# A change to a kernel

A Trainium2 kernel in raw Bass. Each change is traced through the code before it is run; then its result is given, and at the end why.

## The inputs

From the reference program:

~~~python
D_MODEL = 1024
BATCH = 1
SEQ = 512
DEPTH = 1
DEC_BATCH = 8
DEC_SEQ = 1
PAST_LEN = 256
PAGE_SIZE = 128
HEAD_DIM = 64
H_FOX = 8
H_NSA = 8
H_KV = 2
GQA_GROUP = H_NSA // H_KV
W_FOX = H_FOX * HEAD_DIM
W_NSA = H_NSA * HEAD_DIM
W_KV = H_KV * HEAD_DIM
D_FF = 2816
CMP_STRIDE = 16
CMP_LEN = 32
CMP_RATIO = CMP_LEN // CMP_STRIDE
CMP_HIDDEN = HEAD_DIM
SLC_LEN = 64
SLC_TOPN = 16
WINDOW = 512
ROPE_THETA = 10000.0
Q_BLOCK = 128
EPS = 1e-6
NEG = -1e30
FORCE_SCORE = 1e4
N_PAGES = PAST_LEN // PAGE_SIZE
N_POOL = (5 * DEC_BATCH * N_PAGES + 3) // 4
WIN_BUF = min(WINDOW, PAST_LEN)
IN_SPLITS = (W_FOX, W_FOX, W_FOX, H_FOX, W_NSA, 6 * W_KV, 3 * H_NSA)
IN_COLS = W_FOX * 3 + H_FOX + W_NSA + 6 * W_KV + 3 * H_NSA
kernel_name = 'hymba_fox_nsa_macaron_decode_step'
~~~

The reference program's inputs, by name, type and shape:

~~~text
x_prompt: float32 [1, 512, 1024]
x_sample: float32 [8, 1, 1024]
cache_fox_kv: float32 [1, 20, 128, 2, 8, 64]
cache_fox_logf: float32 [1, 20, 128, 8]
cache_nsa_kv: float32 [1, 20, 128, 4, 2, 64]
state_nsa_win_kv: float32 [1, 8, 256, 2, 2, 64]
page_table: int32 [8, 2]
g_ffn1_pre: float32 [1, 1024]
w_ffn1_gate: float32 [1, 1024, 2816]
w_ffn1_up: float32 [1, 1024, 2816]
w_ffn1_down: float32 [1, 2816, 1024]
g_ffn1_post: float32 [1, 1024]
g_mix_pre: float32 [1, 1024]
w_in: float32 [1, 1024, 2848]
b_fox_f: float32 [1, 8]
w_cmpk_1: float32 [1, 2048, 64]
w_cmpk_2: float32 [1, 64, 64]
pe_cmpk: float32 [1, 32, 64]
w_cmpv_1: float32 [1, 2048, 64]
w_cmpv_2: float32 [1, 64, 64]
pe_cmpv: float32 [1, 32, 64]
g_fox_out: float32 [1, 512]
g_nsa_out: float32 [1, 512]
w_out: float32 [1, 1024, 1024]
g_mix_post: float32 [1, 1024]
g_ffn2_pre: float32 [1, 1024]
w_ffn2_gate: float32 [1, 1024, 2816]
w_ffn2_up: float32 [1, 1024, 2816]
w_ffn2_down: float32 [1, 2816, 1024]
g_ffn2_post: float32 [1, 1024]
~~~

## The kernel

This version passes the check below. Parts that the changes do not touch are left out, as marked.

~~~python
from contextlib import ExitStack
import numpy as np
import concourse.bass as bass
from concourse import mybir
F32 = mybir.dt.float32
F32R = mybir.dt.float32r
BF16 = mybir.dt.bfloat16
I32 = mybir.dt.int32
ALU = mybir.AluOpType
ACT = mybir.ActivationFunctionType
AX = mybir.AxisListType
P = 128
D_MODEL, SEQ, DEC, PAST, PAGE = 1024, 512, 8, 256, 128
TOK = SEQ + DEC
HALF = TOK // 2
DH, HF, HN, HKV = 64, 8, 8, 2
D_FF = 2816
CMP_STRIDE, CMP_LEN = 16, 32
THETA, EPS, NEG = 10000.0, 1e-6, -1e30
KT = D_MODEL // P
FT = D_FF // P
QT = SEQ // P
SCALE = DH ** -0.5
GROUPS = (12, 10)
NPG = PAST // PAGE
NPAGE = DEC * NPG
N_POOL = (5 * NPAGE + 3) // 4
NEWK = PAST + 1
N_CMP = (SEQ - CMP_LEN) // CMP_STRIDE + 1
N_CMP_S = (PAST - CMP_LEN) // CMP_STRIDE + 1
XLEN = SEQ + DEC * PAST + CMP_LEN
N_WIN = (XLEN - CMP_LEN) // CMP_STRIDE + 1
KCMP = NEWK + N_CMP_S
ROWS = DEC * HF
WARM = (17, 8)
HSQ_PE = 4
KF_ORDER = (0, 4, 1, 5, 2, 6, 3, 7)
AT_HIDDEN_K, AT_HIDDEN, AT_CMP_KV, AT_CMP_SCORES, AT_CMP_BACK = 8, 9, 13, 14, 21
X_GROUPS = ((0, 4), (4, 12), (12, 21))
GATHER_ACT = {3: (0, 0, 6), 4: (1, 0, 3), 5: (1, 3, 3), 6: (1, 6, 2), 7: (0, 6, 2)}
# ... lines 41 to 51 stand in the diff
GELU = (0.044715, -1.5957691216057308)
GUESTS = (AT_HIDDEN_K, AT_HIDDEN, AT_CMP_KV, AT_CMP_SCORES, AT_CMP_BACK, AT_PICK, AT_FOX_KEYS, AT_NSA_KEYS, AT_TURN, AT_VALUES,
          AT_DECODED)
TILES = (["fg"] + ["fq"] * 4 + ["fk"] * 4 + ["fv"] * 4
         + ["nq"] * 4 + ["cmpk", "slck", "wink", "cmpv", "slcv", "winv"])
NPROJ = len(TILES)
ROPED = ("nq", "cmpk", "slck", "wink")
AUXED = ROPED + ("fg", "fv", "slcv", "winv")
TURNED = ("fg", "fv", "slcv", "winv")
STACKED = ("fq", "nq", "fk", "slck", "wink")
STORED = {5 + n: ("fox", n) for n in range(8)}
STORED.update({17: ("nsa", 0), 20: ("nsa", 1), 18: ("nsa", 2), 21: ("nsa", 3), 19: ("win", 0), 22: ("win", 1)})
CONSTS = [("ident", P), ("ones", P), ("rot", P), ("cos", TOK), ("sin", TOK), ("cmask", P), ("cok", P),
          ("pick", 4 * ROWS), ("is_h", HF), ("is_b", DEC), ("is_kv", HKV), ("eps", 2),
          ("causal", P), ("sel", HF * P)]
GAINS = ["ffn1_pre", "ffn1_post", "mix_pre", "out", "mix_post", "ffn2_pre", "ffn2_post"]
FFN_ITEMS = 2 * FT + 2 * 2 * KT
IT_PROJ = FFN_ITEMS
IT_OUT = IT_PROJ + NPROJ
IT_F2 = IT_OUT + KT
N_ITEMS = IT_F2 + FFN_ITEMS
FFN_STEPS = FFN_ITEMS // 2
def const_columns():
    at, out = 0, {}
    for name, n in CONSTS:
        out[name] = (at, at + n)
        at += n
    return out, at
def ffn_phases():
    out, n, gates = [], 0, 0
    for g, size in enumerate(GROUPS):
        out.append(("gu", g, size, n, gates))
        out.append(("down", g, KT, n + size, gates + size))
        n += size + KT
        gates += size
    return out
def transfers():
    out, k = [], 0
    for f in (1, 2):
        part = []
        for kind, g, size, _, gates in ffn_phases():
            part += [(f"gu{f}", gates + m, 2) if kind == "gu" else (f"down{f}{g}", m, 2) for m in range(size)]
        if f == 1:
            part += [("in", 2 * m, min(2, NPROJ - 2 * m)) for m in range((NPROJ + 1) // 2)]
            part += [("out", 2 * m, 2) for m in range(KT // 2)]
        for name, idx, n in part:
            out.append((name, idx, k, n))
            k += n
    return out
def of_kind(j, kinds):
# ... lines 102 to 107 stand in the diff
        steps += [((t, 0, 3, 0),), ((t, 0, 0, 0), (t, 0, 2, 1)), ((t, 0, 1, 0), (t + 1, 0, 1, 2)),
                  ((t + 1, 0, 3, 0),), ((t + 1, 0, 0, 0), (t + 1, 0, 2, 1))]
    for t in range(4, 8):
        steps += [((t, 0, 3, 0),), ((t, 0, 0, 0), (t, 0, 2, 1)), ((t, 0, 1, 0), (t, 1, 1, 2)),
                  ((t, 1, 3, 0),), ((t, 1, 0, 0), (t, 1, 2, 1))]
    return steps
STEPS = attention_steps()
PAIRS = len(STEPS)
FOX_STEPS = 10
def head(t, j):
    return 2 * (t % 4) + j
def pairs_until(t):
    return max(m for m, parts in enumerate(STEPS) if any(p[0] == t for p in parts)) + 1
def begins(m, s):
    t = STEPS[m][s][0]
    return not any(p[0] == t for parts in STEPS[:m] for p in parts) and all(p[0] != t for p in STEPS[m][:s])
def ends(m, s):
    t = STEPS[m][s][0]
    return pairs_until(t) == m + 1 and all(p[0] != t for p in STEPS[m][s + 1:])
def row_at(m, j, s):
    return 2 * sum(len(parts) for parts in STEPS[:m]) + j * len(STEPS[m]) + s
class Step:
    def __init__(self, phase, par, m=None, i=None):
        self.kind, self.g, self.size, before, gates = phase
        self.number, self.i, self.par = m, i, par
        self.m = m if i is None else i * 2 + (2 + par)
        self.M = self.m + before
        self.gate = self.m + gates
        self.offset = before + 2 + par
def run_ffn(eng, body):
    for phase in ffn_phases():
# ... lines 139 to 146 left out
def layer_kernel(nc, I, O):
    with ExitStack() as ctx:
        made = {}
        def sem(name):
            if name not in made:
                made[name] = ctx.enter_context(nc.semaphore(name))
            return made[name]
        two_halves = {"0": KT, "a": 2 * KT, "o": KT, "b": 2 * KT, "c": 2 * KT}
        halved, once = {"a": (KT - 1,), "b": (KT - 2, KT - 1), "c": (KT - 1,)}, {"0": 1, "a": 2, "b": 2, "c": 2}
        last_halved = {s: KT + len(tiles) for s, tiles in halved.items()}
# ... lines 157 to 159 left out
        signals = {"xhi": stages("0aob", two_halves), "xlo": stages("0aob", two_halves),
# ... lines 161 to 163 left out
                   "mixed": {**stages("ab", two_halves), "c": KT}, "mixed_pool": {"c": KT}, "acc": {s: KT - len(tiles) for s, tiles in halved.items()},
                   "last_out": {s: 2 * len(tiles) for s, tiles in halved.items()},
                   "half_done": {s: len(tiles) for s, tiles in halved.items()},
# ... lines 167 to 199 left out
        cumb = fixed.put("cumb", [P, SEQ], BF16)
        blank = fixed.put("blank", [P, P], BF16)
# ... lines 202 to 219 left out
        WH = dense.put("WH", [P, 2, KT * P], F32R)
        WL = dense.put("WL", [P, 2, KT * P], F32R)
# ... lines 222 to 320 left out
        ps = ctx.enter_context(nc.psum_tensor("ps", [P, 8, 512], F32))
# ... lines 322 to 343 left out
        for d, (_, _, k, n) in enumerate(dmas):
# ... lines 345 to 348 left out
        def item_width(k):
# ... lines 350 to 352 left out
            for kind, g, size, before, _ in ffn_phases():
# ... lines 354 to 372 left out
        def splitter(eng, part):
            def write(k, par, slot, count, j, width):
# ... lines 375 to 379 left out
                if border(k) == 2:
                    if part == "hi":
                        eng.wait_ge(sem("w_raw_third"), 16 * (1 + (k > IT_F2)))
                        nc.scalar.copy(hi, RAWE[:, :]).then_inc(w_hi, 1)
# ... lines 384 to 387 left out
                if part == "hi":
                    if isinstance(k, int) and k == 0:
                        eng.wait_ge(sem("w_raw_first"), 16)
                    else:
                        eng.wait_ge(w_raw[slot], count)
                    nc.scalar.copy(hi[:, 0:width], RAW[:, slot, j, 0:width]).then_inc(w_hi, 1)
# ... lines 394 to 401 left out
            def behind(f, s, e):
# ... lines 403 to 407 left out
                slot, count, j = raw_behind(f, s, e)
                width = (KT if s.kind == "gu" else GROUPS[s.g] // 2) * P
                write(s.M * 2 + (IT_F[f] + 2 + e), (IT_F[f] + e) % 2, slot, count, j, width)
# ... lines 411 to 426 left out
        def scale_p(eng, tensor_scalar, u, s):
            m, j = u // 2, u % 2
            t, br, i, at_block = STEPS[m][s]
# ... lines 430 to 437 left out
        def scaled_count(name, u):
            return sum(scaled_by(i, v % 2) == name for v in range(u + 1) for _, _, i, _ in STEPS[v // 2])
        def turn_out(eng, copy, w, name):
            eng.wait_ge(sem("att_turned"), w + 1)
            if w >= PT_SLOTS:
                eng.wait_ge(sem("att_pv"), (w - PT_SLOTS) // 2 + 1)
            copy(PTS[:, w % PT_SLOTS, :, :],
                 ps[:, 4 + w % 2, :].rearrange("p (a n) -> p a n", n=P)).then_inc(sem(name), 1)
        def gathered(n, group, first, count, odd):
            a, b = X_GROUPS[group]
            seg = PAGE // CMP_STRIDE
            src = view(X[0:64, 0, :, :, :], (2 * a + n) * PAGE + 2 * first + odd,
                       [[2, count], [X_PAGES * 2 * PAGE, HKV], [2 * PAGE, b - a], [CMP_STRIDE, seg]])
            dst = XV if n else XK[first // X_FAR]
            return view(dst[64 * odd:64 * odd + 64, first % X_FAR if n == 0 else first:, :], a * seg,
                        [[HKV * N_SEG, count], [N_SEG, HKV], [seg, b - a], [1, seg]]), src
# ... lines 454 to 464 left out
        def _(sp):
# ... lines 466 to 469 left out
            def stream(first, count):
                for d in range(first, first + count):
# ... lines 472 to 485 left out
            def third_item(k):
                name, idx, _, _ = dmas[where[k][0]]
                sp.dma_start(RAWE[:, :], one_of(name, idx, 0)).then_inc(sem("w_raw_third"), 16)
            def stream_ffn(f, skip):
                for phase in ffn_phases():
                    kind, g, size, before, _ = phase
# ... lines 492 to 494 left out
                    name, idx, k, _ = dmas[first + 2]
# ... lines 496 to 509 left out
            name, idx, _, _ = dmas[0]
# ... lines 511 to 600 left out
        def _(act):
# ... lines 602 to 691 left out
            def ffn(f, s):
                def body(st):
# ... lines 694 to 706 left out
                    if st.kind == "gu":
                        act.wait_ge(sem("hid"), since("hid", f, st.gate + 1))
                        nc.scalar.copy(row(UH, st.m), HT[:, st.par, :]).then_inc(sem("hid_hi"), 1)
# ... lines 710 to 718 left out
            def stacks(j):
# ... lines 720 to 729 left out
                if kind == "fk":
                    nc.scalar.copy(KXF[:, t, :], src[:, 0:SEQ])
                else:
                    for g in range(HKV):
                        part = slice(64 * g, 64 * g + 64)
                        nc.scalar.copy(KXN[part, nsa_keys(kind, g), :], src[part, 0:SEQ])
                new = fk_new[:, t, :] if kind == "fk" else nk_new[:, ("slck", "wink").index(kind), :]
                nc.scalar.copy(new, src[:, SEQ:TOK]).then_inc(sem("stack_hi"), 1)
# ... lines 738 to 742 left out
            def late_part(j):
# ... lines 744 to 748 left out
                elif kind in AUXED:
# ... lines 750 to 759 left out
                    nc.scalar.copy((VTF if fox else VTN)[:, :, c:c + P], turned)
                    n = c if fox else 512 + c
                    nc.scalar.copy(v_new[:, n:n + P], ps[0:DEC, 5, 0:P]).then_inc(sem("turned_out"), 1)
# ... lines 763 to 770 left out
            def forget_out():
# ... lines 772 to 774 left out
                nc.scalar.copy(fg_new[32:40, :], LF[4][32:40, SEQ:TOK]).then_inc(sem("lf_new"), 1)
# ... lines 776 to 790 left out
            def pair_out(t):
                act.wait_ge(sem("att_pv"), pairs_until(t))
                if t >= 4:
                    act.wait_ge(sem("cmp_pv"), t - 3)
                nc.scalar.copy(OT[:, t, 0:SEQ], ps[:, 6 + t % 2, :]).then_inc(sem("att_out"), 1)
# ... lines 796 to 801 left out
            def exponentials(m):
                act.wait_ge(sem("att_max"), m + 1)
                for v in (2 * m, 2 * m + 1):
                    if v >= PR_SLOTS:
                        act.wait_ge(sem("att_turned"), v - PR_SLOTS + 1)
                    for s, (_, _, i, at_block) in enumerate(STEPS[m]):
# ... lines 808 to 814 left out
            def output_square(t, width):
                act.wait_ge(sem("att_out"), t + 1)
# ... lines 817 to 827 left out
            def output_high(t):
                act.wait_ge(sem("att_out"), t + 1)
                nc.scalar.activation(XH[:, t, :], OT[:, t, :], ACT.Copy, scale=gain("out", t)).then_inc(
                    sem("xhi"), 1)
            def guest(m):
                if m in (AT_HIDDEN_K, AT_HIDDEN):
                    n = int(m == AT_HIDDEN)
                    act.wait_ge(sem("cmp_hid"), n + 1)
                    for kv in range(HKV):
                        c = kv * N_SEG
                        q = nc.scalar.copy(HID[64 * kv:64 * kv + 64, n, :], ps[0:64, 4 + n, c:c + N_WIN])
                    q.then_inc(sem("hid_first"), 1)
                elif m == AT_CMP_KV:
                    act.wait_ge(sem("cmp_kv"), 1)
                    for kv in range(HKV):
                        for half in range(2):
                            nc.scalar.copy(KC[64 * half:64 * half + 64, kv, :], ps[64 * kv:64 * kv + 64, 4, 0:32])
                    nc.scalar.copy(kc_new[:, :], ps[:, 4, 32:160]).then_inc(sem("kc_out"), 1)
                elif m == AT_CMP_BACK:
                    act.wait_ge(sem("cmp_back"), 1)
                    nc.scalar.copy(PCT[:, 0, :], ps[:, 4, :]).then_inc(sem("cmp_pct0"), 1)
                elif m == AT_NSA_KEYS:
                    act.wait_ge(sem("d_scored"), 1)
                    nc.scalar.copy(SC[1][:, :], ps[0:ROWS, 4, 0:KCMP]).then_inc(sem("sn_out"), 1)
                elif m == AT_TURN:
                    act.wait_ge(sem("d_turned"), 1)
                    act.wait_ge(sem("pz_cleared"), 1)
                    for n in range(3):
                        for g in range(NPG):
                            q = nc.scalar.copy(view(PZ[n][:, g, :], 0, [[128, 2], [40, 4], [1, HF]]),
                                               view(ps[:, 4, :], (n * NPG + g) * ROWS, [[32, 2], [HF, 4], [1, HF]]))
                    q.then_inc(sem("d_pz"), 1)
            def follow(m):
                if m in GATHER_ACT:
                    group, first, count = GATHER_ACT[m]
                    positions_in(act, group)
                    if m == min(GATHER_ACT):
                        for name in sorted({stored_sem(j) for j in STORED}):
                            act.wait_ge(sem(name), max(stored_count(j) for j in STORED if stored_sem(j) == name))
                    for odd in (0, 1):
                        dst, src = gathered(0, group, first, count, odd)
                        nc.scalar.copy(dst, src).then_inc(sem("keys_gathered"), 1)
                if m in (AT_HIDDEN_K + 1, AT_HIDDEN + 1):
                    n = int(m == AT_HIDDEN + 1)
                    act.wait_ge(sem("gelu_arg"), n + 1)
                    nc.scalar.activation(HG[:, n, :], HG[:, n, :], ACT.Exp, scale=GELU[1]).then_inc(
                        sem("gelu_exp"), 1)
                if m == AT_CMP_SCORES + 2:
                    act.wait_ge(sem("cmp_shift"), 1)
                    nc.scalar.activation(SCM[:, :, :, :], SCM[:, :, :, :], ACT.Exp).then_inc(sem("cmp_exp"), 1)
                if m == AT_FOX_KEYS + 1:
                    act.wait_ge(sem("d_max"), 1)
                    decode_exp(0, 0, 0, NEWK)
                if m == AT_NSA_KEYS + 1:
                    act.wait_ge(sem("d_max"), 2)
                    decode_exp(1, 1, 0, NEWK)
                    decode_exp(2, 2, 0, NEWK)
                    decode_exp(3, 1, NEWK, KCMP)
                if m in OUT_SQUARES:
                    output_square(OUT_SQUARES.index(m), SEQ)
                if m == AT_DECODED + 1:
                    act.wait_ge(sem("o_all"), 1)
                if m in OUT_HIGH:
                    output_high(OUT_HIGH.index(m))
                if m in OUT_SPLIT:
# ... lines 893 to 914 stand in the diff
            project()
            attention()
            output_high(7)
            output_square(7, TOK)
            for g in (0, 1):
                output_log(g)
            for g in (0, 1):
                output_rstd(g)
            for t in range(KT - 2):
                split(IT_OUT + t + 2)
                if t == KT - 3:
                    split(IT_F2)
                act.wait_ge(sem("ydone_b"), t + 1)
                finished("b", t, t % 2, t)
            split(IT_F2 + 1)
            after("b", "ffn2_pre")
            ffn(1, "c")
            after("c", None)
        @block.vector
        def _(dve):
            split, split_behind = splitter(dve, "lo")
            chain = {}
            def link(ins, name="dve_chain"):
                chain[name] = chain.get(name, 0) + 1
                ins.then_inc(sem(name), 1)
                dve.wait_ge(sem(name), chain[name])
            def low(s, name, t):
                dve.wait_ge(sem("xhi"), since("xhi", s, t + 1))
                src = OT if s == "o" else H
                nc.vector.scalar_tensor_tensor(out=XL[:, t, :], in0=src[:, t, :], scalar=gain(name, t),
                                               in1=XH[:, t, :], op0=ALU.mult, op1=ALU.subtract).then_inc(
# ... lines 946 to 1098 left out
            def forget_sums(step):
# ... lines 1100 to 1104 left out
                elif step == 1:
                    link(nc.vector.tensor_copy(cum_hi[r, :], LF[1][r, 0:SEQ]))
                    dve.wait_ge(sem("new_cleared"), 1)
                    nc.vector.tensor_copy(cumb[0:HF, :], LF[1][r, 0:SEQ])
                elif step == 2:
                    link(nc.vector.tensor_tensor(LF[2][r, 0:SEQ], LF[1][r, 0:SEQ], cum_hi[r, :], ALU.subtract))
                    link(nc.vector.tensor_copy(cumb[r, :], LF[2][r, 0:SEQ]))
                else:
                    link(nc.vector.tensor_tensor(LF[3][r, 0:SEQ], LF[2][r, 0:SEQ], cumb[r, :], ALU.subtract))
                    nc.vector.tensor_copy(cumb[64:64 + HF, :], LF[3][r, 0:SEQ]).then_inc(sem("cum_ready"), 1)
# ... lines 1115 to 1153 left out
            def largest(m):
                v, r, parts = 2 * m, row_at(m, 0, 0), STEPS[m]
                dve.wait_ge(sem("att_scored"), v + 2)
                scored = ps[:, score_bank(v):score_bank(v) + 2, :]
                if len({i for _, _, i, _ in parts}) == 1:
# ... lines 1159 to 1161 left out
                else:
                    for s, (_, _, i, at_block) in enumerate(parts):
# ... lines 1164 to 1166 left out
            def divide(m):
                r, n = row_at(m, 0, 0), 2 * len(STEPS[m])
                dve.wait_ge(sem("att_exp"), 2 * m + 2)
                nc.vector.reciprocal(row_inv[:, r:r + n], row_sum[:, r:r + n]).then_inc(sem("att_inv"), 1)
                for u in (2 * m, 2 * m + 1):
                    for s, (_, _, i, _) in enumerate(STEPS[m]):
# ... lines 1173 to 1211 left out
                    nc.vector.tensor_copy(PCT[:, 1, :], ps[:, 5, :]).then_inc(sem("cmp_pct1"), 1)
# ... lines 1213 to 1239 left out
            def follow(m):
                for n, group in GATHER_DVE.get(m, ()):
# ... lines 1242 to 1244 left out
                    for odd in (0, 1):
                        for first, count in ((0, SEGS),) if n else ((0, X_FAR), (X_FAR, SEGS - X_FAR)):
                            dst, src = gathered(n, group, first, count, odd)
# ... lines 1248 to 1301 left out
                    nc.vector.reduce_max(dmax[:, 1:2], SC[1][:, 0:NEWK], AX.X, negate=True)
                    nc.vector.reduce_max(dmax[:, 2:3], SC[2][:, :], AX.X, negate=True)
                    nc.vector.reduce_max(dmax[:, 3:4], SC[1][:, NEWK:KCMP], AX.X, negate=True).then_inc(sem("d_max"), 1)
                if m == AT_NSA_KEYS + 2:
                    dve.wait_ge(sem("d_exp"), 4)
                    link(nc.vector.reciprocal(dinv[:, 1:4], dsum[:, 1:4]))
                    for n, (buf, a, b) in ((1, (1, 0, NEWK)), (2, (2, 0, NEWK)), (3, (1, NEWK, KCMP))):
                        q = nc.vector.tensor_scalar(SC[buf][:, a:b], SC[buf][:, a:b], dinv[:, n:n + 1],
                                                    picked[:, n % 3:n % 3 + 1], ALU.mult, op1=ALU.mult)
                    link(q, "d_p")
                if m == AT_NSA_KEYS + 3:
                    for n in range(3):
                        nc.vector.tensor_scalar(PN[:, n, :], const("is_b")[0:ROWS, :], SC[n][:, PAST:NEWK], None,
                                                ALU.mult)
                    link(nc.vector.memset(PCX[:, :, :], 0.0))
                    nc.vector.tensor_tensor(PCX[:, :, 0:N_CMP_S],
                                            view(SC[1][:, NEWK:KCMP], 0, [[0, DEC], [1, N_CMP_S]]),
                                            view(const("is_b")[0:ROWS, :], 0, [[1, DEC], [0, N_CMP_S]]),
                                            ALU.mult).then_inc(sem("d_pn"), 1)
                if m == AT_VALUES:
                    nc.vector.reduce_sum(OS[:, 0, :], view(EF[:, :, :, :], 0, [[1, DH], [DH, 2 * HF]]), AX.X)
                    nc.vector.reduce_sum(OS[:, 1, :], view(EN[:, :, :, :], 0, [[1, DH], [DH, 2 * HKV]]),
                                         AX.X).then_inc(sem("d_o"), 1)
                if m == AT_DECODED + 1:
                    new = HID[:, 0, 0:8 * DEC].rearrange("p (t b) -> p t b", b=DEC)
                    dve.wait_ge(sem("o_all"), 1)
                    link(nc.vector.tensor_tensor(new, OT[:, :, SEQ:TOK], OT[:, :, SEQ:TOK], ALU.mult))
                    for g in (0, 1):
                        nc.vector.reduce_sum(OACC[:, g, SEQ:TOK], view(HID[:, 0, :], 4 * DEC * g, [[1, DEC], [DEC, 4 - g]]),
                                             AX.X).then_inc(sem("o_new"), 1)
                if m in OUT_LOW:
                    low("o", "out", OUT_LOW.index(m))
# ... lines 1334 to 1353 stand in the diff
            dve.wait_ge(sem("lf_new"), 1)
            attention()
            for t in range(len(OUT_LOW), KT):
                low("o", "out", t)
            split(IT_OUT + 1)
            dve.wait_ge(sem("orstd"), 2)
            for t in range(KT - 2):
                dve.wait_ge(used, IT_OUT + t + 1)
                nc.vector.tensor_tensor(two(Y[:, t, :]), halves(2 * (t % 2)), two(OR[:, 0, :]), ALU.mult)
                link(nc.vector.tensor_tensor(two(OU[:, t % 2, :]), halves(2 * (t % 2) + 1), two(OR[:, 1, :]), ALU.mult))
                if t == KT - 3:
                    split(IT_OUT + t + 2)
                nc.vector.tensor_tensor(Y[:, t, :], Y[:, t, :], OU[:, t % 2, :], ALU.add).then_inc(sem("ydone_b"), 1)
                if t < KT - 3:
                    split(IT_OUT + t + 2)
            last_out("b", 0, KT - 2)
            split(IT_F2)
            last_out("b", 0)
            split(IT_F2 + 1)
            after("b", "ffn2_pre")
            ffn(1, "c")
            after("c", None)
        @block.gpsimd
        def _(pool):
            nc.gpsimd.memset(fg_new[:, :], 0.0)
            nc.gpsimd.memset(blank[:, :], 0.0)
            nc.gpsimd.memset(cumb[:, :], 0.0).then_inc(sem("new_cleared"), 1)
            def accumulate(s, t, par, number):
                if number in halved[s]:
                    return
                pool.wait_ge(sem("ysq"), since("ysq", s, t + 1))
                if number == 0:
# ... lines 1386 to 1448 left out
            def attention():
                for m in range(PAIRS):
                    for u in (2 * m, 2 * m + 1):
                        for s, (_, _, i, _) in enumerate(STEPS[m]):
# ... lines 1453 to 1489 left out
        def _(pe):
# ... lines 1491 to 1510 left out
            def keep_warm(count, bank=7):
                for _ in range(count):
                    nc.tensor.matmul(ps[:, bank, :], cumb[:, 0:P], cumb[:, :], start=True, stop=True)
            def first_products():
                tiles = [(WH[:, 0, :], WL[:, 0, :]), (WH[:, 1, :], WL[:, 1, :]), weight_tiles(2, None)]
                def part(n, kt):
                    hi, lo = tiles[n]
# ... lines 1518 to 1559 left out
            def border_products(s, first):
                tiles = [weight_tiles(first + n, None) for n in range(3)]
                def part(n, kt, h):
                    return half_product(*tiles[n], kt, True, kt, 2 * (0, 1, 3)[n] + h, h, kt == 0, kt == KT - 1)
# ... lines 1564 to 1710 left out
            def scores(v):
                if v >= 4:
                    pe.wait_ge(sem("att_exp"), v - 2)
                parts = STEPS[v // 2]
                for s, (t, br, i, at_block) in enumerate(parts):
                    cols = slice(at_block * P, (at_block + i + 1) * P)
                    for j in (0, 1):
                        h, part = head(t, j), slice(64 * j, 64 * j + 64)
                        QX, KX, k = (QXF, KXF, h // 2) if t < 4 else (QXN, KXN, 2 * br + h // 4)
                        nc.tensor.matmul(ps[:, score_bank(v + j), cols], QX[part, h // 2, i * P:i * P + P],
                                         KX[part, k, 0:(i + 1) * P], start=s == 0, stop=False, skip_group_check=True)
                for j in (0, 1):
                    bank = ps[:, score_bank(v + j), :]
                    for s, (t, _, i, at_block) in enumerate(parts):
                        a, b, h = at_block * P, (at_block + i + 1) * P, head(t, j)
                        if t < 4:
                            nc.tensor.matmul(bank[:, a:b], selb[:, h * P:h * P + P], cumb[:, 0:b - a],
                                             start=False, stop=False, skip_group_check=True)
                        q = nc.tensor.matmul(bank[:, b - P:b], identb[:, :], causalb[:, :], start=False,
                                             stop=s == len(parts) - 1, skip_group_check=True)
                    q.then_inc(sem("att_scored"), 1)
            def turn_p(w):
                for name in ("att_scaled_dve", "att_scaled_pool"):
                    if any(scaled_by(i, w % 2) == name for _, _, i, _ in STEPS[w // 2]):
                        pe.wait_ge(sem(name), scaled_count(name, w))
                if w >= 2:
                    pe.wait_ge(sem("att_odd_out" if w % 2 else "att_even_out"), w // 2)
                for kb in range(QT):
                    q = nc.tensor.transpose(ps[:, 4 + w % 2, kb * P:kb * P + P],
                                            weights(w)[:, kb * P:kb * P + P], ident)
                q.then_inc(sem("att_turned"), 1)
            def weigh(n):
                pe.wait_ge(sem("att_even_out"), n + 1)
                pe.wait_ge(sem("att_odd_out"), n + 1)
                for s, (t, br, i, at_block) in enumerate(STEPS[n]):
                    if begins(n, s) and t >= 2:
                        pe.wait_ge(sem("att_out"), t - 1)
                    for kb in range(i + 1):
                        for j in (0, 1):
                            h = head(t, j)
                            VT, c = (VTF, h * DH) if t < 4 else (VTN, br * P + (h // 4) * DH)
                            q = nc.tensor.matmul(ps[64 * j:64 * j + 64, 6 + t % 2, i * P:i * P + P],
                                                 VT[:, kb, c:c + DH], PTS[:, (2 * n + j) % PT_SLOTS, at_block + kb, :],
                                                 start=begins(n, s) and kb == 0, stop=t < 4 and ends(n, s) and kb == i,
                                                 skip_group_check=True)
                q.then_inc(sem("att_pv"), 1)
                t = STEPS[n][-1][0]
                if t > 4 and ends(n, len(STEPS[n]) - 1):
                    compressed_values(t)
            def compressed_values(t):
                pe.wait_ge(sem("cmp_pct0"), 1)
                pe.wait_ge(sem("cmp_pct1"), 1)
# ... lines 1763 to 1770 stand in the diff
                return t[:, b * 32:b * 32 + 32]
            def hidden_windows(n):
                pe.wait_ge(sem(f"w1_in{n}"), 16 * 4)
                if n == 0:
                    pe.wait_ge(sem("keys_gathered"), 2 * len(GATHER_ACT))
                    pe.wait_ge(sem("last_keys_gathered"), 4)
                else:
                    pe.wait_ge(sem("values_gathered"), 2 * len(X_GROUPS))
                for j in range(SEGS):
                    x = XV[:, j, :] if n else XK[j // X_FAR][:, j % X_FAR, :]
                    q = nc.tensor.matmul(ps[:, 4 + n, 0:HKV * N_SEG],
                                         W1[:, n, j, :, :].rearrange("p a c -> p (a c)"), x,
                                         start=j == 0, stop=j == SEGS - 1)
                q.then_inc(sem("cmp_hid"), 1)
            def compressed_kv():
                pe.wait_ge(sem("w2_in"), 16)
                pe.wait_ge(sem("cmp_gelu"), 2)
                nc.tensor.matmul(ps[:, 4, 0:N_WIN - 1], W2[:, 0, :], HID[:, 0, 0:N_WIN - 1],
                                 start=True, stop=True).then_inc(sem("cmp_kv"), 1)
                nc.tensor.matmul(ps[0:32, 5, 0:P], HID[:, 1, 0:32], W2[:, 1, :], start=True, stop=True,
                                 skip_group_check=True)
                nc.tensor.matmul(ps[:, 5, P:2 * P], HID[:, 1, 32:160], W2[:, 1, :],
                                 start=True, stop=True, skip_group_check=True).then_inc(sem("cmp_kv"), 1)
            def compressed_scores():
                pe.wait_ge(sem("kc_out"), 1)
                for i in range(QT):
                    for h in range(HN):
                        part, c = slice(64 * (h % 2), 64 * (h % 2) + 64), 128 * i + 32 * (h // 2)
                        q = nc.tensor.matmul(ps[:, 4 + h % 2, c:c + 32], QXN[part, h // 2, i * P:i * P + P],
                                             KC[part, h // 4, :], start=True, stop=True, skip_group_check=True)
                q.then_inc(sem("cmp_scored"), 1)
# ... lines 1802 to 1815 left out
            def fox_keys():
# ... lines 1817 to 1819 left out
                for m in range(DEC // 2):
                    for t in range(4):
                        for n in (2 * m, 2 * m + 1):
                            b = KF_ORDER[n]
                            q = nc.tensor.matmul(ps[ROWS * (t % 2):ROWS * (t % 2) + ROWS, 4, 0:NEWK][rows_of(b)],
                                                 only(QBF[:, t, :], b), KF[n][:, t, :], start=m == 0 and t < 2,
                                                 stop=m == 3 and t >= 2, skip_group_check=True)
                q.then_inc(sem("kf_scored"), 1)
            def nsa_keys_of_decode():
                pe.wait_ge(sem("kdw_new"), 1)
                pe.wait_ge(sem("kd_in"), 16 * NPAGE)
                for b in KF_ORDER:
                    nc.tensor.matmul(ps[rows_of(b), 4, 0:NEWK], only(QBN, b), KD[:, b, :],
                                     start=b % 4 == 0, stop=b % 4 == 3, skip_group_check=True)
                for b in KF_ORDER:
                    q = nc.tensor.matmul(ps[rows_of(b), 4, NEWK:KCMP], only(QBN, b), kc_new[:, 16 * b:16 * b + N_CMP_S],
                                         start=False, stop=b % 4 == 3, skip_group_check=True)
                q.then_inc(sem("d_scored"), 1)
                pe.wait_ge(sem("kw_in"), 16)
                for b in KF_ORDER:
                    q = nc.tensor.matmul(ps[rows_of(b), 5, 0:NEWK], only(QBN, b), KW[:, b, :],
                                         start=b % 4 == 0, stop=b % 4 == 3, skip_group_check=True)
# ... lines 1842 to 1855 left out
            def decode_values():
                pe.wait_ge(sem("vf_in"), 16 * NPAGE)
                for b in KF_ORDER:
                    for h in range(NPG):
                        g = b * NPG + h
                        nc.tensor.matmul(ps[ROWS * h:ROWS * h + ROWS, 4, :][rows_of(b)], only(PZ[0][:, h, :], b),
                                         VF[g // 8][:, g % 8, :], start=b % 4 == 0, stop=h == 1 and b % 4 == 3,
                                         skip_group_check=True)
                nc.tensor.matmul(ps[0:ROWS, 4, :], PNT[:, 0, :], v_new[:, 0:512], start=False,
                                 stop=True, skip_group_check=True).then_inc(sem("d_pv"), 1)
                pe.wait_ge(sem("vs_in"), 16 * NPAGE)
                pe.wait_ge(sem("vw_in"), 16)
                for h in range(NPG):
                    for m in range(DEC // 2):
                        for n, V in ((1, VS), (2, VW)):
                            for b in (m, m + 4):
                                nc.tensor.matmul(ps[ROWS * (n - 1):ROWS * n, 5, 0:P][rows_of(b)],
                                                 only(PZ[n][:, h, :], b), V[:, b * NPG + h, :], start=h + m == 0,
                                                 stop=False, skip_group_check=True)
                for n in (1, 2):
                    nc.tensor.matmul(ps[ROWS * (n - 1):ROWS * n, 5, 0:P], PNT[:, n, :],
                                     v_new[:, 384 + n * P:512 + n * P], start=False, stop=n == 2,
                                     skip_group_check=True)
                nc.tensor.matmul(ps[0:ROWS, 5, 0:P], PCZ[:, :], vc_new[:, :], start=False, stop=True,
                                 skip_group_check=True).then_inc(sem("d_pv"), 1)
# ... lines 1881 to 1902 left out
                    nsa_keys_of_decode()
                elif m == AT_TURN:
                    turn_decode()
                elif m == AT_VALUES:
                    decode_values()
                elif m == AT_DECODED:
                    decoded()
            def emptied(m):
                if m == AT_HIDDEN_K:
                    pe.wait_ge(sem("hid_k_out"), 1)
                elif m == AT_HIDDEN:
                    pe.wait_ge(sem("hid_v_out"), 1)
                elif m == AT_CMP_KV:
                    pe.wait_ge(sem("kc_out"), 1)
                    pe.wait_ge(sem("vc_out"), 1)
                elif m == AT_CMP_SCORES:
                    pe.wait_ge(sem("cmp_rows_out"), 1)
                elif m == AT_CMP_BACK:
                    pe.wait_ge(sem("cmp_pct0"), 1)
                    pe.wait_ge(sem("cmp_pct1"), 1)
                elif m == AT_PICK:
                    pe.wait_ge(sem("gb_out"), 1)
                elif m == AT_FOX_KEYS:
                    pe.wait_ge(sem("sf_out"), 1)
                elif m == AT_NSA_KEYS:
                    pe.wait_ge(sem("sn_out"), 1)
                    pe.wait_ge(sem("sw_out"), 1)
                elif m == AT_TURN:
                    pe.wait_ge(sem("d_pz"), 1)
                    pe.wait_ge(sem("d_pnt"), 1)
                elif m == AT_VALUES:
                    pe.wait_ge(sem("e_out"), 1)
                elif m == AT_DECODED:
                    pe.wait_ge(sem("o_all"), 1)
            def stay_warm(n, count):
                t = STEPS[n][-1][0]
                if n + 1 == pairs_until(t):
                    t += 1
                if t >= 2:
                    pe.wait_ge(sem("att_out"), t - 1)
                for _ in range(count):
                    nc.tensor.matmul(ps[:, 6 + t % 2, :], blank[:, :], cumb[:, :], start=False, stop=False,
# ... lines 1945 to 1952 stand in the diff
                        pe.wait_ge(sem("stack_lo"), 2)
                    if 2 <= m < PAIRS and m - 1 not in GUESTS:
# ... lines 1955 to 1975 stand in the diff
            first_scores()
            attention()
            def by_groups(t):
                for g in (0, 1):
                    if t == 1:
                        pe.wait_ge(sem("oss_ln"), g + 1)
                    slot = 2 * (t % 2) + g
                    for kt in range(4 * g, 4 * g + 4):
                        if t == 0:
                            pe.wait_ge(sem("xlo"), since("xlo", "o", kt + 1))
                        cols = slice(kt * P, kt * P + P)
                        for p, (w, x) in enumerate(((WH, XH), (WH, XL), (WL, XH))):
                            for half in (0, 1):
                                q = nc.tensor.matmul(ps[:, 2 * slot + half, 0:HALF], w[:, (IT_OUT + t) % 2, cols],
                                                     x[:, kt, half * HALF:(half + 1) * HALF],
                                                     start=kt % 4 == 0 and p == 0, stop=kt % 4 == 3 and p == 2)
                    if t == 0 and g == 0:
                        pe.wait_ge(sem("oacc"), 3)
                        pe.wait_ge(sem("o_new"), 2)
                        all_partitions(OACC[:, 0, :], 2).then_inc(sem("oss"), 1)
                        pe.wait_ge(sem("att_out"), 8)
                        pe.wait_ge(sem("oacc"), 5)
                        all_partitions(OACC[:, 1, :], 3, stop=False)
                        pe.wait_ge(sem("osq"), 8)
                        all_partitions(OSQ[:, 2, :], 3, start=False).then_inc(sem("oss"), 1)
                q.then_inc(used, 1)
            for t in range(KT - 2):
                ready(IT_OUT + t)
                if t >= 2:
                    pe.wait_ge(sem("ydone_b"), t - 1)
                by_groups(t)
# ... lines 2007 to 2059 left out
def lay_out(x):
# ... lines 2061 to 2091 left out
    tiles = [fg, w[:, 0:fox], w[:, nq:kv]] + [w[:, kv + P * n:kv + P * n + P] for n in order]
    out["w_in"] = items(np.concatenate(tiles, axis=1)).reshape(NPROJ, P, KT * P)
# ... lines 2094 to 2123 left out
    I = {n: nc.dram_tensor(f"in_{n}", a.shape, mybir.dt.from_np(a.dtype), kind="ExternalInput").ap()
         for n, a in arrays.items()}
# ... lines 2126 to 2143 left out
~~~

## The check

Each version is built for the chip and then run in the instruction-level simulator with its race detector on. The run must end, and the outputs must be finite and agree with the reference within bounds. A version can fail by a data race, a semaphore race, a deadlock, NaN or inf, wrong values, a read of memory that it has not written, or a refusal by the build. The simulator fills memory that was never written with NaN and refuses most reads of bytes that still belong to an earlier tile. The race detector takes semaphore waits and drains, with what follows from them, as order. Queue order serves between TensorE's matmuls and transposes, except in the row-tile case below; on another engine it does not order a compute instruction's write after an earlier compute instruction's read, whatever the distance. It also counts as data races, when nothing orders them, two engines on one PSUM bank and 32-partition quadrant, reads included; two matmuls from different row tiles of one tiling mode into one bank and quadrant; and two Pool instructions in which different Q7 cores both read or both write the same 16 partitions, the cores being counted from each operand's start partition. A wait on an engine's compute instruction covers its earlier compute instructions. Most reads of SBUF or PSUM bytes last written under another tensor's name are refused, padding included.

## Change 1, to the kernel above

~~~diff
--- before.py
+++ after.py
@@ -41,11 +41,11 @@
 GATHER_DVE = {3: ((1, 0),), 5: ((1, 1),), 6: ((0, 2),), 7: ((1, 2),)}
 AT_PICK, AT_FOX_KEYS, AT_NSA_KEYS, AT_TURN, AT_VALUES, AT_DECODED = 10, 12, 16, 20, 22, 24
 CMP_LATE = 22
-WARM_BEFORE_GUEST, WARM_BEFORE_TURN = {24: 8}, {13: 7, 31: 3, 32: 6}
+WARM_BEFORE_GUEST, WARM_BEFORE_TURN = {24: 8}, {13: 7, 30: 3, 31: 6}
 OUT_SQUARES = (18, 19, 20, 21, 23, 25, 30)
 OUT_HIGH = (25, 26, 27, 28, 29, 30, 31)
 OUT_SPLIT = (27, 30)
-OUT_LOW = (26, 27, 28, 29, 30, 31, 32)
+OUT_LOW = (26, 27, 28, 29, 30, 31)
 X_PAGES = SEQ // PAGE + NPAGE + 1
 N_SEG = X_PAGES * PAGE // CMP_STRIDE
 SEGS = CMP_STRIDE // 2
@@ -102,6 +102,7 @@
     return sum(t in kinds for t in TILES[:j])
 PT_SLOTS = 6
 PR_SLOTS = 8
+TURN_LAG, VALUES_LAG = 2, 3
 def attention_steps():
     steps = []
     for t in (0, 2):
@@ -893,22 +894,22 @@
                     split(IT_OUT + OUT_SPLIT.index(m))
             def attention():
                 tiles = list(range(8))
-                for m in range(PAIRS + 3):
+                for m in range(PAIRS + TURN_LAG):
                     if m == 2:
                         ropes_free()
                     if m < PAIRS and m - 1 in GUESTS:
                         exponentials(m)
-                    if m >= 3 and m not in GUESTS:
-                        turn_out(act, nc.scalar.copy, 2 * (m - 3) + 1, "att_odd_out")
+                    if m >= TURN_LAG and m not in GUESTS:
+                        turn_out(act, nc.scalar.copy, 2 * (m - TURN_LAG) + 1, "att_odd_out")
                     if m < 2:
                         late_part(NPROJ - 2 + m)
                     if m < PAIRS and m - 1 not in GUESTS:
                         exponentials(m)
                     if m in GUESTS:
                         guest(m)
-                        turn_out(act, nc.scalar.copy, 2 * (m - 3) + 1, "att_odd_out")
+                        turn_out(act, nc.scalar.copy, 2 * (m - TURN_LAG) + 1, "att_odd_out")
                     follow(m)
-                    if tiles and m >= pairs_until(tiles[0]) + 4 and (tiles[0] != 4 or m >= CMP_LATE):
+                    if tiles and m >= pairs_until(tiles[0]) + VALUES_LAG and (tiles[0] != 4 or m >= CMP_LATE):
                         pair_out(tiles.pop(0))
                 for t in tiles:
                     pair_out(t)
@@ -1334,20 +1335,20 @@
                 if m == OUT_SPLIT[0] + 3:
                     split(IT_OUT)
             def attention():
-                for m in range(PAIRS + 3):
-                    if m == 3:
+                for m in range(PAIRS + TURN_LAG):
+                    if m == TURN_LAG:
                         dve.wait_ge(sem("turned_out"), of_kind(NPROJ, TURNED))
                     if m < PAIRS and m - 1 in GUESTS:
                         largest(m)
-                    if m >= 3 and m not in GUESTS:
-                        turn_out(dve, nc.vector.tensor_copy, 2 * (m - 3), "att_even_out")
+                    if m >= TURN_LAG and m not in GUESTS:
+                        turn_out(dve, nc.vector.tensor_copy, 2 * (m - TURN_LAG), "att_even_out")
                     if m < PAIRS and m - 1 not in GUESTS:
                         largest(m)
                     if 1 <= m <= PAIRS:
                         divide(m - 1)
                     if m in GUESTS:
                         guest(m)
-                        turn_out(dve, nc.vector.tensor_copy, 2 * (m - 3), "att_even_out")
+                        turn_out(dve, nc.vector.tensor_copy, 2 * (m - TURN_LAG), "att_even_out")
                     follow(m)
             project()
             dve.wait_ge(sem("lf_stored"), 16)
@@ -1763,8 +1764,8 @@
                 nc.tensor.matmul(ps[:, 6 + t % 2, :], VCZ[:, t - 4, :], PCT[:, (t - 4) // 2, :], start=False,
                                  stop=True, skip_group_check=True).then_inc(sem("cmp_pv"), 1)
             def banks_free(m):
-                pe.wait_ge(sem("att_even_out"), m - 3)
-                pe.wait_ge(sem("att_odd_out"), m - 3)
+                pe.wait_ge(sem("att_even_out"), m - TURN_LAG)
+                pe.wait_ge(sem("att_odd_out"), m - TURN_LAG)
             def rows_of(b):
                 return slice(32 * (b // 4), 32 * (b // 4) + 32)
             def only(t, b):
@@ -1945,8 +1946,8 @@
                                      skip_group_check=True)
             def attention():
                 pe.wait_ge(sem("new_cleared"), 1)
-                for m in range(PAIRS + 4):
-                    if m == 3:
+                for m in range(PAIRS + VALUES_LAG):
+                    if m == TURN_LAG:
                         pe.wait_ge(sem("turned_out"), of_kind(NPROJ, TURNED))
                     if m == FOX_STEPS:
                         pe.wait_ge(sem("stack_hi"), of_kind(NPROJ, STACKED))
@@ -1955,21 +1956,21 @@
                         scores(2 * m)
                     if m in GUESTS:
                         if m in WARM_BEFORE_GUEST:
-                            stay_warm(m - 5, WARM_BEFORE_GUEST[m])
+                            stay_warm(m - VALUES_LAG - 1, WARM_BEFORE_GUEST[m])
                         guest(m)
-                        weigh(m - 4)
+                        weigh(m - VALUES_LAG)
                         if m == FOX_STEPS - 1:
                             pe.wait_ge(sem("stack_hi"), of_kind(NPROJ, STACKED))
                             pe.wait_ge(sem("stack_lo"), 2)
                         scores(2 * m + 2)
                         emptied(m)
                     if m in WARM_BEFORE_TURN:
-                        stay_warm(m - 4 if m in GUESTS else m - 5, WARM_BEFORE_TURN[m])
-                    if 3 <= m < PAIRS + 3:
-                        turn_p(2 * (m - 3))
-                        turn_p(2 * (m - 3) + 1)
-                    if m >= 4 and m not in GUESTS:
-                        weigh(m - 4)
+                        stay_warm(m - VALUES_LAG if m in GUESTS else m - VALUES_LAG - 1, WARM_BEFORE_TURN[m])
+                    if TURN_LAG <= m < PAIRS + TURN_LAG:
+                        turn_p(2 * (m - TURN_LAG))
+                        turn_p(2 * (m - TURN_LAG) + 1)
+                    if m >= VALUES_LAG and m not in GUESTS:
+                        weigh(m - VALUES_LAG)
                     if m == CMP_LATE:
                         compressed_values(4)
             project()
~~~

### Trace

1. The hunks, in order.
- Constants: `WARM_BEFORE_TURN` keys 31 and 32 become 30 and 31; `OUT_LOW` loses 32.
- `TURN_LAG, VALUES_LAG = 2, 3` are new and replace literals 3 and 4.
- ACT `attention`: loop length, `turn_out` index (bank 5, PTS, `att_odd_out`), and the `pair_out` threshold (banks 6/7, OT, `att_out`).
- DVE `attention`: loop length, `turned_out` wait at m=2, `turn_out` index (`att_even_out`).
- PE `banks_free`: wait values become m-2.
- PE `attention`: loop length, `turned_out` wait, `stay_warm` arguments, `weigh` and `turn_p` indices.

2. Step table. t=0 occupies steps 0-2, t=1 2-4, t=2 5-7, t=3 7-9, t=4 10-14, t=5 15-19, t=6 20-24, t=7 25-29. PAIRS is 30; `pairs_until` is 3, 5, 8, 10, 15, 20, 25, 30. GUESTS are 8, 9, 10, 12, 13, 14, 16, 20, 21, 22, 24.

3. Loop bounds. `turn_p` runs for m=2..31, steps 0..29. `weigh(m - VALUES_LAG)` runs for m=3..32, steps 0..29. ACT and DVE run m=0..31, so each copies 30 turned halves. `OUT_HIGH` and the shortened `OUT_LOW` end at 31; the DVE tail `for t in range(len(OUT_LOW), KT)` now covers tiles 6 and 7. No iteration is lost.

4. Does the earlier first turn collide with late projection work in bank 5? `late_part(NPROJ - 2 + m)` runs on ACT at m=0 and 1, before its first `turn_out` at m=2. PE waits `turned_out` in full at m=2 before `turn_p(0)`, and DVE waits before its copy. The printed `turned_out` copies are therefore ahead of the first turn. What the omitted part of `late_part` waits for is not visible; nothing printed contradicts this.

5. Does the shorter distance deadlock? At PE m=2, `turn_p(0)` needs the scaled weights of step 0, produced after `divide(0)` in DVE iteration 1. `divide(0)` needs `att_exp` 2, from ACT iteration 0. Middle trip m=12, a guest: `banks_free(12)` asks 10 of `att_even_out`, that is steps 0..9, copied at iteration 11. Then `weigh(9)` asks 10 also, and `scores(26)` asks `att_exp` 24, steps 0..11, issued by ACT at iteration 11. `emptied(12)` precedes `turn_p(20)`. At m=31 `turn_p(58)` needs `divide(29)`, DVE m=30. No cycle appears in the printed waits.

6. PTS reuse. `turn_out` of w=2(m-2) waits `att_pv` at `(w - PT_SLOTS) // 2 + 1` = m-4. PE has issued `weigh(m-4)` at iteration m-1, giving m-3. The wait names exactly the step that read slot w%6, step (w-6)/2. Closed. PR waits in `exponentials` are unchanged; for v=8 they ask for `att_turned` 1, which comes earlier now.

7. `stay_warm`. At m=13 (guest) n=10, t=4, bank 6, after `weigh(10)`. At m=24, n=20, t=6, bank 6, `att_out` 5 wanted. At m=30, n=26, t=7, bank 7, `att_out` 6; at m=31, n=27, the same. Each lands on the tile open at that time, after its first `weigh`, with zero weights from `blank`. Closed.

8. `weigh` reuse of banks 6/7. t=2 begins at step 5, PE m=8, and wants `att_out` 1 from `pair_out(0)` at ACT m=6. t=3: PE m=10, ACT m=8. t=4: PE m=13, ACT m=11. t=5: PE m=18, ACT m=13. t=6: PE m=23 wants `att_out` 5, given by `pair_out(4)` at ACT m=22 because of `m >= CMP_LATE`. These waits are reachable.

9. Now `compressed_values`. There are two call sites: inside `weigh` when `t > 4 and ends(...)`, and at `if m == CMP_LATE: compressed_values(4)`. Both raise the one semaphore `cmp_pv`, and `pair_out(t)` counts it with `act.wait_ge(sem("cmp_pv"), t - 3)`. This presumes the order 4, 5, 6, 7. Does the shift keep that order?

With lag 4, `weigh(19)` ran at m=23, after `compressed_values(4)` at m=22. With lag 3, `weigh(19)` runs at m=22. m=22 is `AT_VALUES`, a guest, so `weigh(m - VALUES_LAG)` is in the guest branch. `STEPS[19]` has t=5 last, and `pairs_until(5)` = 20 = 19+1, so `ends` holds and `compressed_values(5)` issues there, writing bank 7 and taking `cmp_pv` to 1. Next come `scores(46)`, `emptied(22)`, `turn_p(40)`, `turn_p(41)`, and only then `compressed_values(4)` writes bank 6 and takes `cmp_pv` to 2.

10. What does ACT do at m=22? Tile 4 heads the list, 22 >= 15+3 and 22 >= `CMP_LATE`. After `turn_out` of w=41 and `follow(22)`, `pair_out(4)` runs. Its waits are `att_pv` 15, met long before, and `cmp_pv` 1, met by `compressed_values(5)`. Its read is `ps[:, 6 + t % 2, :]`, bank 6, all 128 partitions.

Does another wait order it after `compressed_values(4)`? `turn_out(41)` waits `att_turned` 42, raised by the last transpose of `turn_p(41)`, which is issued before `compressed_values(4)`. Later PE work does not help, and a wait on a PE instruction covers only earlier ones. In the other direction, `compressed_values(4)` waits only `cmp_pct0` and `cmp_pct1`, raised in guest 21. It has no wait on `att_out` 5; that one stands in `weigh(20)` at m=23, after it.

So a TensorE write of bank 6 and a ScalarE read of bank 6, same quadrants, have no order. The Trainium skill's page on PSUM says that two engines on one bank and quadrant at once raise a collision and colliding reads return wrong data. The timing is close too: ACT frees up right after `turn_p(41)`, just when PE reaches the matmul.

11. Remaining tiles. `pair_out(5)` at m=23 wants `cmp_pv` 2, which now follows both calls. `pair_out(6)` wants 3, from `weigh(24)` at PE m=27; ACT reaches it at m=28. `pair_out(7)` wants 4 after the loop. `output_square` at m=23 wants `att_out` 5, given at 22; at 30, 7, given at 28. `output_high(6)` at 31 wants 7. These are in order.

12. Weighing. The swapped order of `compressed_values(5)` and `compressed_values(4)` leaves `pair_out(4)` guarded by the wrong increment. The unordered write and read of bank 6 exist on every schedule, so a detector over wait order should report them. Both increments come from one in-order PE queue, so the semaphore itself is not ambiguous. Wrong values in OT tile 4 (compressed branch missing) would be a consequence seen only later. No earlier fault was found. The forecast is a data race on PSUM bank 6 between `compressed_values(4)` and `pair_out(4)`.

Verdict before the run: it fails with a data race (chance of passing: 4 in 100).

### Result

The version failed with a data race.

~~~text
PsumBankConflict: PSUM bank conflict (core 0): Activation READ(ps) and the earlier PE WRITE(ps) both use PSUM bank 6, partitions 0-31, and nothing orders them: the earlier instruction is PE instruction #5063 and engine Activation is only synchronized with PE instructions through #5062.
Prior Instruction I-9801 :  PE Matmult wait:S[cmp_pct1]>=1 out=[dt.float32@ps_set+3072:[[4096, 128], [1, 512]]] in=[dt.float32@PCT_160_set:[[1024, 128], [1, 512]], dt.float32@VCZ_106_set:[[512, 128], [1, 128]]] start_tensor_calc=False stop_tensor_calc=True tile_size=(128, 128) tile_position=(0, 0)  update:S[cmp_pv]++1
Current Instruction I-2184 : ACT TensorCopy wait:S[cmp_pv]>=1 out=[dt.float32@OT_89_set+2080:[[4160, 128], [1, 512]]] in=[dt.float32@ps_set+3072:[[4096, 128], [1, 512]]]  update:S[att_out]++1
~~~

## Trying a fix

Steps 9 and 10 found this fault: PE #5063, I-9801, is `compressed_values(4)` writing bank 6; I-2184 is `pair_out(4)`, released by tile 5's `cmp_pv` increment and covered only through #5062. Issuing tile 4's call before `weigh(19)` makes the counts match the tiles again.

~~~diff
--- before.py
+++ after.py
@@ -1959,4 +1959,6 @@
                             stay_warm(m - VALUES_LAG - 1, WARM_BEFORE_GUEST[m])
                         guest(m)
+                        if m == CMP_LATE:
+                            compressed_values(4)
                         weigh(m - VALUES_LAG)
                         if m == FOX_STEPS - 1:
@@ -1972,6 +1974,4 @@
                     if m >= VALUES_LAG and m not in GUESTS:
                         weigh(m - VALUES_LAG)
-                    if m == CMP_LATE:
-                        compressed_values(4)
             project()
             first_scores()
~~~

Step 22 is a guest, so the moved call still runs once. It raises `cmp_pv` to 1 and `weigh(19)` raises it to 2, which `pair_out(4)` and `pair_out(5)` want. Both PCT halves were already awaited in `emptied(21)`, so no new cycle arises. Bank 6 stays untouched until `weigh(20)` waits for `att_out` 5. The remaining risk is a later buffer reuse in left-out lines that the first race hid. Chance of passing: 86 in 100.

The patched version passed the check.

The run confirms that issuing `compressed_values(4)` ahead of `weigh(19)` cures the race and that the shorter lags then pass; the patched version was not run on a chip. Both lags stay, and no wait is added. "Bank 6 stays untouched until `weigh(20)`" is false: `pair_out(4)` reads it in between; what holds is that no further write comes before `weigh(20)`. The printed code shows no other place to mend.

## Why change 1 failed

A wait on a shared count proves only that enough increments came, so a wait for n covers a tile only if that tile's increment is always among the first n. Here `pair_out(4)` waits for the first, so tile 4's increment has to come first. Before the change, only the spacing of trips kept that order: no wait ties the fixed `CMP_LATE` call to `weigh(19)`.

The rule on banks comes from the message and the PSUM page. A read that ran first would miss the compressed term, so a chip could give wrong values; none was used.

The trace in hindsight. Steps 9 and 10 decided it, and both hold: the order of the two increments at trip 22, and the lack of any other ACT wait that covers the write.

Step 10's "raised in guest 21" is printed in full for `cmp_pct0`; for `cmp_pct1` the DVE condition above the raise is left out, so that half is unproved rather than wrong.

Step 4 rested on the left-out part of `late_part`, and the scaling in step 5 on partly left-out lines. The failing run could not settle deadlock after its stop; the patched version ran to the end.

To carry over. When a lag in a software pipeline changes, check each producer pinned to a fixed trip, like `CMP_LATE`, against its siblings that move with the lag: a wait on a shared counting semaphore covers a tile only if that tile's increment is still among those counted, unless another wait covers it.
